# A change to a kernel

A Trainium2 kernel in raw Bass. Each change is traced through the code before it is run; then its result is given, and at the end why.

## The inputs

From the reference program:

~~~python
D_MODEL = 1024
BATCH = 1
SEQ = 256
DEPTH = 1
GROUP_HEADS = 4
HEAD_DIM = 64
GROUP_WIDTH = GROUP_HEADS * HEAD_DIM
N_GROUPS = 4
D_MIX = N_GROUPS * GROUP_WIDTH
IN_SIZES = (GROUP_WIDTH, GROUP_WIDTH, GROUP_WIDTH, GROUP_WIDTH, GROUP_HEADS, GROUP_HEADS, GROUP_WIDTH, GROUP_WIDTH, GROUP_WIDTH, GROUP_WIDTH, GROUP_WIDTH, GROUP_WIDTH, GROUP_WIDTH, GROUP_WIDTH, GROUP_WIDTH, GROUP_WIDTH)
N_IN = sum(IN_SIZES)
MLSTM_F_OFFSET = 4 * GROUP_WIDTH + GROUP_HEADS
MLSTM_CHUNK = 64
HGRN_CHUNK = 64
SCONV_WIDTH = 3
MOBA_BLOCK = 256
MOBA_TOPK = 3
MOBA_QCHUNK = 32
REL_BUCKETS = 32
REL_MAX_DIST = 128
N_MEM = 256
CROSS_HEADS = 4
CROSS_HEAD_DIM = 128
CROSS_WIDTH = CROSS_HEADS * CROSS_HEAD_DIM
D_FF = 2816
FFN_CONV_WIDTH = 3
RMS_EPS = 1e-6
NEG_BIG = -1e30
FOX_HEADS = 8
NSA_HEADS = 8
NSA_GROUPS = 2
NSA_HPG = NSA_HEADS // NSA_GROUPS
BRANCH_WIDTH = 512
N_BRANCH = 2
N_NSA_BRANCH = 3
ROPE_DIM = HEAD_DIM // 4
ROPE_THETA = 500000.0
Q_BLOCK = 128
CMP_LEN = 32
def setup_inputs(seed=0):
    out = dict(first_inputs(seed))
    for name, value in second_inputs(seed + 1).items():
        if name != "x":
            out[name + "_2"] = value
    return out
def setup_inputs(seed=0):
    import zlib
    import numpy as np
    out = dict(_drawn_inputs(seed))
    spreads = {}
    factors = {'mlstm_norm': 3.443,
     'hgrn_norm': 3.324,
     'ffn_conv_b': 8.0,
     'norm_mix_2': 8.0,
     'fox_f_bias_2': 64.0,
     'nsa_cmp_pos_2': 8.0,
     'norm_ffn_2': 8.0,
     'peer_u_2': 2.932,
     'norm_final_2': 8.122}
    for name, (base, spread) in spreads.items():
        noise = np.random.default_rng([zlib.crc32(name.encode()), seed]).standard_normal(out[name].shape)
        drawn = base * np.exp(spread * noise) if base else spread * noise
        out[name] = jnp.asarray(drawn.astype(out[name].dtype))
    for name, factor in factors.items():
        out[name] = (out[name] * factor).astype(out[name].dtype)
    return out
~~~

## The kernel

This version passes the check below. Parts that the changes do not touch are left out, as marked.

~~~python
from contextlib import ExitStack
import numpy as np
import concourse.bass as bass
from concourse import mybir
P = 128
T = 256
NT = T // P
DM = 1024
KC = DM // P
PC = 1024
NR = 4
NB = 4
# ... lines 13 to 18 left out
NKEY = 128
PH = 8
TOPK = 16
NE = NKEY * NKEY
# ... lines 23 to 28 left out
GW = 256
O_MQ, O_MK, O_MV, O_MO = 0, GW, 2 * GW, 3 * GW
O_GI, O_GF = 4 * GW, 4 * GW + 4
O_C = 4 * GW + 8
O_CB, O_CC, O_CH, O_AQ, O_AK, O_AV, O_HQ, O_HF, O_HI, O_HG = (O_C + k * GW for k in range(10))
# ... lines 34 to 50 left out
COLS = {}
_at = 0
for _name, _w in [("b1", 18), ("bi", 1), ("bf", 1), ("g_mix", 8), ("g_mem", 8), ("g_cross", 8), ("g_ffn", 8),
                  ("g_mix2", 8), ("g_ffn2", 8), ("sconv", 6), ("lb", 2), ("fconv", 66), ("fb", 22), ("foxb", 1), ("rel", 4), ("w2k", 128), ("w2v", 64), ("wg1", 64), ("wg2", 256), ("pos", 64)]:
    COLS[_name] = (_at, _w)
    _at += _w
NCOLS = _at
# ... lines 58 to 73 left out
ROUTES_AT = (36, 68)
EXP_AT = (28, 60)
AHEAD_TABLE = 32
AHEAD = ROUTES_AT[1] + AHEAD_TABLE
EB = E0 + AHEAD
EC = EB + AHEAD
REST = NKEY - AHEAD
NPIECE = E0 + 2 * NKEY
def piece_u(n):
    return E0 + n if n < AHEAD else EC + max(2 * (n - AHEAD) - 1, 0)
def piece_v(n):
    return EB + (n + 2) % AHEAD if n < AHEAD else EC + min(2 * (n - AHEAD) + 2, 2 * REST - 1)
# ... lines 86 to 206 left out
def build(nc, a):
    with ExitStack() as ctx:
        sems = {}
        def S(name):
            if name not in sems:
                sems[name] = ctx.enter_context(nc.semaphore(name))
            return sems[name]
# ... lines 214 to 216 left out
        small = sb("small", 0, 160)
        wide = max(-(-NCOLS // 8) * 8, 3 * T)
        columns = sb("cols", 160, wide)
        cols = columns[:, 0:NCOLS]
        at = 160 + wide
        fixc = sb("fixc", at, 256)
# ... lines 223 to 230 left out
        gwh, gwl = sb("gwh", at, 320, F32R), sb("gwl", at + 320, 320, F32R)
# ... lines 232 to 242 left out
            def take(self, n):
                at, self.at = self.at, self.at + -(-n // 8) * 8
                assert self.at <= AREA, (self.at, AREA)
                return area[:, at:at + n]
        def K(name, lo=0, n=None):
            at, w = CONST[name]
            if at < 256:
                return fixc[:, at + lo:at + (w if n is None else lo + n)]
            at -= 256
            return const[:, at + lo:at + (w if n is None else lo + n)]
        def C(name, lo=0, n=1):
            at, _ = COLS[name]
            return cols[:, at + lo:at + lo + n]
        ident = K("ident")
        pl = Place(0)
# ... lines 258 to 261 left out
        gain = pl.take(DM)
# ... lines 263 to 274 left out
        r1 = pl.take(4 * NT * GW).rearrange("p (k t n) -> p k t n", k=4, t=NT)
        RR = {"hi": r1[:, 0], "av": r1[:, 1], "mo": r1[:, 2], "hg": r1[:, 3]}
        rows1 = pl.take(7 * GW)
# ... lines 278 to 282 left out
        ya = pl.take(NT * GW).rearrange("p (t n) -> p t n", t=NT)
# ... lines 284 to 286 left out
        hm = pl.take(NT * GW).rearrange("p (t n) -> p t n", t=NT)
        ho = pl.take(NT * GW).rearrange("p (t n) -> p t n", t=NT)
# ... lines 289 to 291 left out
        hk = pl.take(512)
        memr = area[:, pl.at - NT * DM:pl.at].rearrange("p (t d) -> p t d", t=NT)
        pad = pl.take(2 * 258).rearrange("p (k t) -> p k t", k=2)
        oc = hgD
        relv = gain[:, 0:512]
        sel4 = pl.take(512).rearrange("p (h t) -> p h t", h=4)
        cqT = t1[:, 0:4]
        pl = Place(stage)
        hidh, hidl = (z.rearrange("p (k t) -> p k t", k=FC) for z in split("hid", pl, FC * T))
        ht = pl.take(T)
        gpad = pl.take(2 * 258).rearrange("p (k t) -> p k t", k=2)
        fa = pl.take(2 * T).rearrange("p (k t) -> p k t", k=2)
        pl = Place(stage)
        fox = pl.take(16 * T).rearrange("p (s h t) -> p s h t", s=2, h=8)
        foxh = fox.rearrange("p s (c e) t -> p s c e t", e=2)
        t2 = pl.take(6 * T).rearrange("p (k t) -> p k t", k=6)
        nqT, kkT = t2[:, 0:4], t2[:, 4:6]
        kc2 = pl.take(4 * T).rearrange("p (j g t) -> p j g t", j=2, g=2)
        kw = pl.take(2 * 16 * 2 * NCMP).rearrange("p (j l n g) -> p j l n g", j=2, l=16, n=NCMP)
        kwh, kwl = (z.rearrange("p (j l n) -> p j l n", j=2, l=16) for z in split("kw", pl, 2 * 16 * 2 * NCMP))
        fv = pl.take(NT * 512).rearrange("p (t n) -> p t n", t=NT)
        vv = pl.take(NT * 256).rearrange("p (t n) -> p t n", t=NT)
        ng = pl.take(NT * 24).rearrange("p (t n) -> p t n", t=NT)
        rt = pl.take(2 * 512).rearrange("p (b n) -> p b n", b=2)
        gates2 = rt[:, 0, 0:T]
        cb = pl.take(6 * T).rearrange("p (k t) -> p k t", k=6)
        chid = pl.take(64).rearrange("p (j n) -> p j n", j=2)
        ckc = pl.take(96).rearrange("p (k n) -> p k n", k=3)
        cvr = pl.take(128).rearrange("p (g d) -> p g d", g=2)
        ofox = pl.take(NT * 512).rearrange("p (t n) -> p t n", t=NT)
        onsa = pl.take(NT * 512).rearrange("p (t n) -> p t n", t=NT)
        ott = pl.take(512)
        crow = ott[0:2 * NCMP].rearrange("p (j s n) -> p j s n", j=2, s=2)
        mg = pl.take(NT * 2 * DM).rearrange("p (t b n) -> p t b n", t=NT, b=2)
        pl = Place(stage)
        pqT = pl.take(16 * T).rearrange("p (k t) -> p k t", k=16)
        keys = pl.take(16 * NKEY).rearrange("p (k n) -> p k n", k=16)
        ps = pl.take(NT * 16 * NKEY).rearrange("p (t k n) -> p t k n", t=NT, k=16)
        top = pl.take(16 * TOPK).rearrange("p (k n) -> p k n", k=16)
        topi = pl.take(16 * TOPK).rearrange("p (k n) -> p k n", k=16)
        best = pl.take(PH * TOPK).rearrange("p (h n) -> p h n", h=PH)
        besti = pl.take(PH * TOPK).rearrange("p (h n) -> p h n", h=PH)
        part = pl.take(2 * PH * TOPK).rearrange("p (k h n) -> p k h n", k=2, h=PH)
        pick = pl.take(PH * TOPK * TOPK).rearrange("p (h k j) -> p h k j", h=PH, k=TOPK)
        cand = pick.rearrange("p h k j -> p h (k j)")
# ... lines 337 to 343 stand in the diff
        gel = pl.take(4 * T).rearrange("p (r t) -> p r t", r=4)
        ch, cl = (z.rearrange("p (r t) -> p r t", r=2) for z in split("coef", pl, 2 * T))
        pl = Place(free)
        hot = pl.take(2 * 2 * 4 * NKEY).rearrange("p (b s q n) -> p b s q n", b=2, s=2, q=4)
        hm3 = hm.rearrange("p t (h d) -> p t h d", h=4)
        relvec = nc.dram_tensor("relvec", [4, P, 512], F32).ap()
        xkeep = nc.dram_tensor("xkeep", [P, NT * DM], F32).ap()
        ahead = nc.dram_tensor("ahead", [AHEAD, P, T], F32).ap()
        ss, rms_x, rms, rstd = small[:, 0:4], small[:, 4:6], small[:, 6:8], small[:, 8:10]
        lbw = small[:, 10:18]
        hnm, hnr = (small[:, 18:26], small[:, 134:142]), (small[:, 26:34], small[:, 142:150])
        amx = small[:, 36:68].rearrange("p (b n) -> p b n", b=4)
        asum = small[:, 68:100].rearrange("p (b n) -> p b n", b=4)
        ars = small[:, 100:108]
        rc = small[:, 108:124].rearrange("p (q t h) -> p q t h", q=2, t=2)
        den = small[:, 124:132]
        wsum, wrec, wneg = small[:, 134:142], small[:, 142:150], small[:, 150:158]
        eps = small[:, 158:159]
        bank_ready = [S(f"bank{b}_ready") for b in range(NB)]
        def got(eng, name):
            n = JOB[name]
            eng.wait_ge(bank_ready[n % NB], n // NB + 1)
            return ring[:, n % NB, :]
        def stepper(eng, chain):
            counts = {}
            def link(ins, name=chain):
                counts[name] = counts.get(name, 0) + 1
                ins.then_inc(S(name), 1)
                eng.wait_ge(S(name), counts[name])
            return link
        block = ctx.enter_context(nc.Block())
        npiece = NPIECE
# ... lines 376 to 382 stand in the diff
            for q in range(min(NR, npiece)):
                load(q, q)
            sp.dma_start(const, a["consts"][:, 256:NCONST]).then_inc(S("ld_masks"), 16)
            rounds = npiece // NR - 1
            if rounds > 0:
                with sp.Fori(0, rounds) as i:
                    for b in range(NR):
                        sp.wait_ge(S("lo_ready"), NR * i + b + 1)
                        load(NR * i + NR + b, b)
# ... lines 392 to 398 stand in the diff
                sp.dma_start(a["out"][0, t * P:(t + 1) * P], x[:, t, :]).then_inc(S("stored"), 16)
            sp.wait_ge(S("stored"), 16 * NT)
        @block.tensor
        def _(pe):
            mm = nc.tensor.matmul
            def bank(name):
                n = JOB[name]
                if n >= NB:
                    _, sem, value = JOBS[n - NB]
                    pe.wait_ge(S(sem), value)
                return ring[:, n % NB, :]
            def done(ins, name):
                ins.then_inc(bank_ready[JOB[name] % NB], 1)
            fences = [0]
            def fence(ins):
                fences[0] += 1
                ins.then_inc(S("pe_fence"), 1)
                pe.wait_ge(S("pe_fence"), fences[0])
            def piece(key, k):
                q = 2 * SLOT_AT[key] + k
                pe.wait_ge(S("lo_ready"), q + 1)
                return q, q % NR
            def mm3(out, w, x, first, last, q=0):
                ins = mm(out, w[0], x[0], start=first, stop=False)
                if q > 0:
                    ins.then_inc(S("piece_free"), 1)
                mm(out, w[0], x[1], start=False, stop=False)
                return mm(out, w[1], x[0], start=False, stop=last)
            def part(b, f):
                return f(hi[:, b, :]), f(lo[:, b, :])
            X2 = (XH, XL)
            def norm_T(k):
                banks = [bank(("xn", k, j)).rearrange("p (i t) -> p i t", i=2) for j in range(4)]
                for t in range(NT):
                    for c in range(KC):
                        if c % 4 == 0:
                            pe.wait_ge(S("xn_ready"), 2 * (NT * k + t) + 1 + c // 4)
                        ins = nc.tensor.transpose(banks[c // 2][:, c % 2, t * P:(t + 1) * P], xn[:, t, c * P:(c + 1) * P],
                                                  ident)
                        if t and c % 2:
                            done(ins, ("xn", k, c // 2))
            def proj_fresh(name, key, k):
# ... lines 441 to 610 left out
            pe.wait_ge(S("ld_const"), 16)
# ... lines 612 to 651 left out
            gw1 = tuple(z[:, 0:64].rearrange("p (c n) -> p c n", c=KC) for z in (gwh, gwl))
# ... lines 653 to 737 left out
            for i, key in enumerate(T2):
# ... lines 739 to 742 left out
                if i == 0:
                    gw2 = tuple(z[:, 64:320].rearrange("p (c n) -> p c n", c=KC) for z in (gwh, gwl))
# ... lines 745 to 843 left out
            def routes_T(t):
# ... lines 845 to 847 left out
                for k in range(3):
                    ins = nc.tensor.transpose(turned_routes[:, k, :], rout[:, k, :], ident)
                ins.then_inc(S("routes_turned"), 1)
            pe.nop().then_inc(S("early_gelu"), 2)
# ... lines 852 to 863 left out
            pe.nop().then_inc(S("hot_used"), 2)
            for t in range(NT):
                with pe.Fori(AHEAD_TABLE // 8 * t, AHEAD_TABLE // 8 * (t + 1)) as i:
                    for j in range(8):
# ... lines 868 to 870 left out
                        for k in range(4):
                            ins = mm(ring[:, j % NB, k * NKEY:(k + 1) * NKEY], hot[:, j % 2, 0, k, :],
# ... lines 873 to 877 left out
            pe.wait_ge(S("early_gelu"), AHEAD + 2)
            pe.nop().then_inc(S("ex_used"), 2)
# ... lines 880 to 882 left out
                for c in range(KC):
                    w = part(r, lambda z: z[:, c * P:(c + 1) * P])
                    ins = mm(ring[:, b, 0:T], w[0], XH[:, c, :], start=c == 0, stop=False)
                    if c == 0:
                        ins.then_inc(S("piece_free"), 1)
                    mm(ring[:, b, 0:T], w[0], XL[:, c, :], start=False, stop=False)
                    ins = mm(ring[:, b, 0:T], w[1], XH[:, c, :], start=False, stop=c == KC - 1)
                ins.then_inc(S("ex_hidden"), 1)
            def spread(n, b, q, r, start=False, stop=False):
                pe.wait_ge(S("lo_ready"), q + 1)
                pe.wait_ge(S("ex_coef"), n + 3)
                for t in range(NT):
                    tok = slice(t * P, (t + 1) * P)
                    for n_ in range(2):
                        v = part(r, lambda z: z[:, n_ * 512:(n_ + 1) * 512])
                        o = acc[:, t, n_, :]
                        ins = mm(o, ch[:, b % 2, tok], v[0], start=start, stop=False, skip_group_check=not start)
                        if (t, n_) == (0, 0):
                            ins.then_inc(S("piece_free"), 1)
                        mm(o, ch[:, b % 2, tok], v[1], start=False, stop=False, skip_group_check=True)
                        ins = mm(o, cl[:, b % 2, tok], v[0], start=False, stop=stop)
                    if stop:
                        ins.then_inc(S("acc_ready"), 1)
                if not stop:
                    ins.then_inc(S("ex_used"), 1)
            for b in range(EU):
                spread(b, b, EB + b, (EB + b) % NR, start=b == 0)
            with pe.Fori(1, AHEAD // EU) as i:
                for b in range(EU):
                    spread(EU * i + b, b, EU * i + (EB + b), (EB + b) % NR)
            hidden(EC, EC % NR, 0)
            with pe.Fori(0, REST // EU - 1) as i:
                for b in range(EU):
                    q = 2 * b + 1
                    hidden(EC + q + 2 * EU * i, (EC + q) % NR, (b + 1) % EU)
                    spread(EU * i + (AHEAD + b), b, EC + q + 1 + 2 * EU * i, (EC + q + 1) % NR)
            for n in range(NKEY - EU, NKEY):
                if n < NKEY - 1:
                    hidden(piece_u(n + 1), piece_u(n + 1) % NR, (n + 1) % EU)
                spread(n, n % EU, piece_v(n), piece_v(n) % NR, stop=n == NKEY - 1)
        @block.scalar
        def _(act):
# ... lines 925 to 931 stand in the diff
                link(A(out[:, t:t + 1], at, ACT.Sqrt, scale=1.0 / DM, bias=eps), "rms")
            def x_roots(resid):
                for t in range(NT):
                    act.wait_ge(S("resid" if t else "resid_first"), resid)
                    root_of(x[:, t, :], t, rms_x)
            def acc_roots(use):
                root_ready()
                for t in range(NT):
                    act.wait_ge(S("acc_ready"), NT * (use - 1) + t + 1)
                    root_of(accf[:, t, :], t, rms, "acc_squared")
            def round_piece(q, r):
                act.wait_ge(S(f"raw{r}"), 16 * (q // NR + 1) if isinstance(q, int) else q[1])
                if not isinstance(q, int) or q >= NR:
                    act.wait_ge(S("piece_free"), (q if isinstance(q, int) else q[0]) - NR + 1)
                A(hi[:, r, :], raw[:, r, :], ACT.Copy).then_inc(S("hi_ready"), 1)
            def feed(key):
                q = 2 * SLOT_AT[key] + 2
                for q in (q, q + 1):
                    if q < npiece:
                        round_piece(q, q % NR)
            def norm_T(k, g):
                for j in range(4):
                    b = got(act, ("xn", k, j)).rearrange("p (i t) -> p i t", i=2)
                    for i in range(2):
                        c = 2 * j + i
                        ins = A(XH[:, c, :], b[:, i, :], ACT.Copy, scale=C(g, c))
                    link(ins, "xnh_ready")
            def turned(name, c):
                b = got(act, name).rearrange("p (c t) -> p c t", c=2)
                link(A(XH[:, c:c + 2, :], b, ACT.Copy), "xh_ready")
            def copy_job(name, dst, sem, func=ACT.Copy):
                b = got(act, name)
                link(A(dst, b[:, 0:dst.free_size()] if dst.ndim == 2 else
                       b.rearrange("p (k t) -> p k t", k=2)[:, :, 0:dst.shape[2]], func), sem)
            def merge_copy(j):
                act.wait_ge(S("merge_done"), j + 1)
                link(A(mg[:, :, j // 4, (j % 4) * 256:(j % 4) * 256 + 256],
                       acc[:, j % 4 // 2, j % 2, :].rearrange("p (t n) -> p t n", t=2), ACT.Copy), "merge_gated")
            def attention(units, u0):
                for i in range(len(units) + 1):
                    if i < len(units):
                        u = u0 + i
                        kind, t, heads, n = UNITS[u]
                        act.wait_ge(S("att_max"), u + 1)
                        for k in range(len(heads)):
                            ins = A(attP[:, u % 2, k * n:(k + 1) * n], attS[:, u % 2, k * n:(k + 1) * n], ACT.Exp,
                                    bias=amx[:, u % 4, k:k + 1], accum_out=asum[:, u % 4, k:k + 1])
                        link(ins, "att_exp")
                    if units is ATT3 and i == 0:
                        link(A(cvr[0:NCMP].rearrange("p g d -> p (g d)"), got(act, ("cv2",))[0:NCMP, 0:P], ACT.Copy),
                             "cv2_done")
                    if units is ATT1:
                        kind, k = name = MEM[i]
                        feed(name)
                        copy_job(name, ckT[:, 2 * k:2 * k + 2, :] if kind == "ck" else cv[:, :, 256 * k:256 * k + 256],
                                 "ckv_copied")
                    halves = merge_halves(i) if units is ATT3 else []
                    for j, t in halves:
                        if t == 0:
                            feed(("merge", j))
                    if i >= 1:
                        u = u0 + i - 1
                        kind, t, heads, n = UNITS[u]
                        b = got(act, ("turn", u))
                        k = min(n, P)
                        m = len(heads) * n // k * P
                        if u >= 2:
                            got(act, ("pv", u - 2))
                        link(A(attT[0:k, u % 2, 0:m], b[0:k, 0:m], ACT.Copy), "att_turned")
                    for j, t in halves:
# ... lines 1002 to 1022 stand in the diff
            def input_copy(i):
                name = T1[i][0]
                b = got(act, ("T1", i)).rearrange("p (k t) -> p k t", k=2)
                func = {"hf": ACT.Sigmoid, "hq": ACT.Silu}.get(name, ACT.Identity)
                A(TT[name][:, 0, :], b[:, 0, :], func, bias=C("b1", 2 * i))
                link(A(TT[name][:, 1, :], b[:, 1, :], func, bias=C("b1", 2 * i + 1)), "t1_copied")
            def level_exp(lv):
                act.wait_ge(S("hg_d"), lv)
                link(A(hgD[:, lv % 2, :], hgD[:, lv % 2, :], ACT.Exp), "hg_e")
            def mlstm_exp(u):
                act.wait_ge(S("ml_arg"), u + 1)
                link(A(EW[:, u % 2, :], EW[:, u % 2, :], ACT.Exp), "ml_exp")
            feed(IN1[0])
            input_copy(0)
            feed(IN1[1])
            b = got(act, ("gate",)).rearrange("p (k t) -> p k t", k=2)
            link(A(gi[0:4, 0, :], b[0:4, 0, :], ACT.Identity, bias=C("bi")[0:4]))
            link(A(gi[0:4, 1, :], b[0:4, 1, :], ACT.Identity, bias=C("bf")[0:4]), "gates_copied")
            link(A(gi[0:4, 2, :], gi[0:4, 1, :], ACT.Abs))
            link(A(gi[0:4, 2, :], gi[0:4, 2, :], ACT.Exp, scale=-1.0))
            link(A(gi[0:4, 2, :], gi[0:4, 2, :], ACT.Ln, bias=1.0), "ml_ln")
            input_copy(1)
            act.wait_ge(S("lb_shift"), 1)
            link(A(lbw[:, 2:4], lbw[:, 0:2], ACT.Exp), "lb_exp")
            link(A(relv[0:4, :], got(act, ("bias",))[0:4, :], ACT.Copy), "relvec_copied")
            act.dma_start(relvec, relv[0:4, :].unsqueeze(1).to_broadcast([4, P, 512])).then_inc(S("relvec_out"), 16)
            feed(IN1[2])
            act.wait_ge(S("hg_f"), 1)
            link(A(hgX[:, 1, :], hgX[:, 0, :], ACT.Ln), "hg_ln")
            input_copy(2)
            feed(IN1[3])
            act.wait_ge(S("ml_rows"), 1)
            link(A(gi[0:4, 3, :], gi[0:4, 7, :], ACT.Exp, scale=-1.0), "ml_em")
            level_exp(1)
            input_copy(3)
            for n in range(4, 11):
                feed(IN1[n])
                level_exp(n - 2)
                if n < len(T1):
                    input_copy(n)
            feed(IN1[11])
            act.wait_ge(S("relvec_out"), 16)
            for h in range(4):
                for tt, tile_, n in ((0, rel0, 128), (1, rel1, 256)):
                    act.dma_start(tile_[:, h, :], bass.AP(relvec.tensor, h * P * 512 + 255 - tt * P, [[511, P], [1, n]])
                                  ).then_inc(S("ld_rel"), 16)
            load_gain(0, gain)
# ... lines 1070 to 1078 left out
            for k in range(2):
                act.wait_ge(S("hn_ms"), k + 1)
                link(A(hnr[k], hnm[k], ACT.Sqrt), "hn_rt")
# ... lines 1082 to 1088 left out
            load_gain(1, gain)
# ... lines 1090 to 1100 left out
            load_gain(2, gain)
            norm_T(3, "g_ffn")
            act.wait_ge(S("gpad_zero"), 1)
            for f in range(FC + 1):
                if f < FC:
                    feed(("up", f))
                    b = got(act, ("up", f))
                    link(A(gpad[:, f % 2, 2:258], b[:, 0:T], ACT.Copy), "ff_gate")
# ... lines 1109 to 1118 left out
            for i in range(7):
# ... lines 1120 to 1127 left out
                if i < 4:
                    b = got(act, ("T2", i)).rearrange("p (k t) -> p k t", k=2)
                    c = 2 * (i % 2)
                    A(foxh[0:HD, i // 2, c:c + 2, 0, :], b[0:HD], ACT.Copy)
                    link(A(foxh[HD:P, i // 2, c:c + 2, 1, :], b[HD:P], ACT.Copy), "t2_copied")
                else:
                    copy_job(("T2", i), t2[:, 2 * i - 8:2 * i - 6, :], "t2_copied")
                if i == 1:
                    link(A(ng, got(act, ("ngT",))[:, 0:64].rearrange("p (t n) -> p t n", t=NT)[:, :, 8:32], ACT.Copy), "ng_ready")
            for j, name in enumerate((("kc",), ("vc",))):
                feed(name)
                b = got(act, name).rearrange("p (k t) -> p k t", k=2)
                A(kc2[0:HD, j, :, :], b[0:HD], ACT.Copy)
                A(kc2[HD:P, j, :, T - 1:T], b[HD:P, :, T - 1:T], ACT.Copy)
                link(A(kc2[HD:P, j, :, 0:T - 1], b[HD:P, :, 1:T], ACT.Copy), "t2_copied")
# ... lines 1143 to 1149 left out
            link(A(crow.rearrange("p j s n -> p (j s n)"), got(act, ("crow",))[0:2 * NCMP], ACT.Copy), "crow_copied")
# ... lines 1151 to 1157 left out
            link(A(ckc[:, 0, 0:30], got(act, ("ck2",))[:, 0:30], ACT.Copy), "ck2_done")
# ... lines 1159 to 1165 left out
            for i in range(4):
                link(A(XH[:, 4 * (i % 2):4 * (i % 2) + 4, i // 2 * P:(i // 2 + 1) * P],
                       got(act, ("mT", i)).rearrange("p (c t) -> p c t", c=4), ACT.Copy), "mTh_ready")
# ... lines 1169 to 1178 left out
            for t in range(NT):
                for q in range(4):
                    b = got(act, ("ps", t, q))
                    link(A(ps[:, t, 4 * q:4 * q + 4, :].rearrange("p k n -> p (k n)"), b, ACT.Copy), "ps_copied")
# ... lines 1183 to 1185 left out
            def activate_ahead(m, k, i):
# ... lines 1187 to 1191 left out
                act.dma_start(ahead[bass.ds(n, 1)].rearrange("o p t -> (o p) t"), early[:, k % 2, :]
                              ).then_inc(S(f"early_out{k % 2}"), 16)
            for k in range(2):
                act.nop().then_inc(S(f"early_out{k}"), 16)
# ... lines 1196 to 1203 left out
                    link(A(best, best, ACT.Exp), "best_exp")
            act.wait_ge(S("hot_ready"), 1)
            act.wait_ge(S("x_out"), 16)
            act.nop().then_inc(S("tabled"), 4)
            with act.Fori(0, AHEAD_TABLE // 4) as i:
                for j in range(4):
                    round_ahead(ROUTES_AT[1] + j, i)
                    for q in (2 * j, 2 * j + 1):
                        g = 8 * i + q
                        act.wait_ge(S("hot_used"), g + 3)
                        A(table[:, bass.ds(4 * g, 4), :], ring[:, q % NB, :].rearrange("p (t n) -> p t n", t=4),
                          ACT.Copy).then_inc(S("tabled"), 1)
                    activate_ahead(ROUTES_AT[1] + j, j, i)
            def activate(n, b):
                act.wait_ge(S("ex_hidden"), n - (AHEAD - 1))
                act.wait_ge(S("ex_coef"), n - 1)
                A(gel[:, b, :], ring[:, b, 0:T], ACT.Gelu).then_inc(S("ex_gelu"), 1)
            for k in range(2):
                act.wait_ge(S(f"early_out{k}"), 16 * (AHEAD // 2 + 1))
            act.wait_ge(S("hot_used"), T // 4 + 2)
            def gel_load(n, b):
                act.dma_start(gel[:, b, :], ahead[bass.ds(n - 2, 1)].rearrange("o p t -> (o p) t")
                              ).then_inc(S(f"gel_in{b}"), 16)
            for n in range(2, 6):
                gel_load(n, n % EU)
            for n in range(EU):
                round_piece(EB + n + 2, (EB + n + 2) % NR)
            with act.Fori(1, AHEAD // EU - 1) as i:
                for b in range(EU):
                    act.wait_ge(S("ex_coef"), EU * i + b + 1)
                    gel_load(EU * i + b + 2, (b + 2) % EU)
                    q = EB + b + 2
                    round_piece((q + EU * i, 16 * (q // NR + 1) + 16 * (EU // NR) * i), q % NR)
            for n in range(AHEAD - EU, AHEAD):
                if n + 2 < AHEAD:
                    act.wait_ge(S("ex_coef"), n + 1)
                    gel_load(n + 2, (n + 2) % EU)
                round_piece(EB + n + 2, (EB + n + 2) % NR)
            with act.Fori(0, REST // EU - 1) as i:
                for b in range(EU):
                    q = EC + 2 * b + 2
                    round_piece((q + 2 * EU * i, 16 * (q // NR + 1) + 16 * (2 * EU // NR) * i), q % NR)
# ... lines 1246 to 1251 stand in the diff
                    round_piece(q, q % NR)
# ... lines 1253 to 1260 stand in the diff
        def _(pool):
            G = nc.gpsimd
            pool.wait_ge(S("acc_ready"), NT * 3)
            for s in range(2):
                G.memset(foxh[HD:P, s, :, 0, :], 0.0).then_inc(S("fox_zero"), 1)
                G.memset(foxh[0:HD, s, :, 1, :], 0.0).then_inc(S("fox_zero"), 1)
            pool.wait_ge(S("fox_zero"), 4)
            def heads(e):
                return ident[0:8, 0:8].rearrange("p (c e) -> p c e", e=2)[:, :, e].unsqueeze(2).to_broadcast([8, 4, T])
            def decays(k):
                return cb[0:8, k, :].unsqueeze(1).to_broadcast([8, 4, T])
            G.tensor_copy(foxh[64:72, 1, :, 0, :], heads(0)).then_inc(S("fox_rows"), 1)
            G.tensor_copy(foxh[0:8, 1, :, 1, :], heads(1)).then_inc(S("fox_rows"), 1)
            G.tensor_copy(foxh[96:104, 0, :, 0, :], heads(0)).then_inc(S("fox_rows"), 1)
            G.tensor_copy(foxh[32:40, 0, :, 1, :], heads(1)).then_inc(S("fox_rows"), 1)
            pool.wait_ge(S("fox_decay"), 1)
            G.tensor_copy(foxh[64:72, 0, :, 0, :], decays(4)).then_inc(S("fox_rows"), 1)
            G.tensor_copy(foxh[0:8, 0, :, 1, :], decays(4)).then_inc(S("fox_rows"), 1)
            G.tensor_copy(foxh[96:104, 1, :, 0, :], decays(5)).then_inc(S("fox_rows"), 1)
            G.tensor_copy(foxh[32:40, 1, :, 1, :], decays(5)).then_inc(S("fox_rows"), 1)
        @block.vector
        def _(dve):
            link = stepper(dve, "dve_step")
            V = nc.vector
            tt, ts, stt = V.tensor_tensor, V.tensor_scalar, V.scalar_tensor_tensor
            roots = [0]
            def inverse(t, src):
                roots[0] += 1
                dve.wait_ge(S("rms"), roots[0])
                link(V.reciprocal(rstd[:, t:t + 1], src[:, t:t + 1]))
            def normed(src, root):
                for t in range(NT):
                    inverse(t, root)
                    for h in range(2):
                        half = slice(h * DM // 2, (h + 1) * DM // 2)
                        ins = ts(xn[:, t, half], src[:, t, half], rstd[:, t:t + 1], None, ALU.mult)
                        ins.then_inc(S("xn_ready"), 1)
            def rest_norm(k, g):
                for j in range(4):
                    b = got(dve, ("xn", k, j)).rearrange("p (i t) -> p i t", i=2)
                    dve.wait_ge(S("xnh_ready"), 4 * k + j + 1)
                    for i in range(2):
# ... lines 1303 to 1319 left out
            def post_norm(use):
                dve.wait_ge(S("ld_gain"), 16 * use)
                for t in range(NT):
                    dve.wait_ge(S("acc_squared"), NT * (use - 1) + t + 1)
                    link(tt(tmp, accf[:, t, :], gain, ALU.mult), "acc_free")
# ... lines 1325 to 1327 left out
            def attention(units, u0):
                for i in range(len(units) + 2):
# ... lines 1330 to 1353 left out
                    if units is ATT1:
                        if i < len(MEM):
                            feed(MEM[i])
                        if i == 0:
                            head_norm(0, hm, rows1[:, 5 * GW:6 * GW], RR["mo"])
                        if i == 1:
                            head_norm(1, ho, rows1[:, 6 * GW:7 * GW], RR["hg"])
# ... lines 1361 to 1393 left out
            def head_norm(k, src, g, gates):
# ... lines 1395 to 1398 left out
                link(tt(src, src, g.unsqueeze(1).to_broadcast([P, NT, GW]), ALU.mult))
                dve.wait_ge(S("gates_ready"), 1)
                link(tt(src, src, gates, ALU.mult), "hn_done")
            link(V.memset(eps, EPS), "eps_ready")
            normed(x, rms_x)
            dve.wait_ge(S("ld_cols"), 16)
# ... lines 1405 to 1407 left out
            dve.wait_ge(S("gwh_ready"), 1)
            gw = cols[:, COLS["wg1"][0]:COLS["wg1"][0] + 320]
            link(tt(gwl, gw, gwh.bitcast(F32), ALU.subtract), "gw_split")
            normed(memr, rms)
            dve.wait_ge(S("ld_const"), 16)
# ... lines 1413 to 1475 left out
            def row_copy(i):
                name = R1[i][0]
                b = got(dve, ("R1", i)).rearrange("p (t n) -> p t n", t=2)
                bias = rows1[:, i * GW:(i + 1) * GW]
# ... lines 1480 to 1484 left out
                else:
                    link(tt(RR[name], b, bias.unsqueeze(1).to_broadcast([P, NT, GW]), ALU.add), "r1_copied")
# ... lines 1487 to 1492 left out
            dve.wait_ge(S("ld_rows1"), 16)
# ... lines 1494 to 1543 left out
            for t in range(NT):
                link(V.tensor_copy(ho[:, t, :], got(dve, ("hO", t))[:, 0:GW]), "hg_out")
# ... lines 1546 to 1654 left out
            dve.nop().then_inc(S("acc_free"), NT)
# ... lines 1656 to 1664 left out
            def routes_T(t):
                dve.wait_ge(S("routes_turned"), t + 1)
                link(V.tensor_copy(rT[:, :, t * P:(t + 1) * P], turned_routes), "rT_copied")
            for t in range(NT):
# ... lines 1669 to 1696 left out
                for h in range(PH):
                    ins = tt(cand[:, h, :].rearrange("p (a b) -> p a b", a=TOPK),
                             top[:, 2 * h, :].unsqueeze(2).to_broadcast([P, TOPK, TOPK]),
                             top[:, 2 * h + 1, :].unsqueeze(1).to_broadcast([P, TOPK, TOPK]), ALU.add)
                    spent(0.42)
                link(ins)
                for h in range(PH):
# ... lines 1704 to 1706 left out
                for h in range(PH):
# ... lines 1708 to 1711 left out
                for h in range(PH):
# ... lines 1713 to 1715 left out
                for h in range(PH):
# ... lines 1717 to 1720 left out
                link(tt(best, best, wneg.unsqueeze(2).to_broadcast([P, PH, TOPK]), ALU.add), "best_ready")
# ... lines 1722 to 1724 left out
                for side in range(2):
                    link(tt(pick.rearrange("p h k j -> p (h k) j"),
                            part[:, side].rearrange("p h k -> p (h k)").unsqueeze(2).to_broadcast([P, P, TOPK]),
                            K("iota16").unsqueeze(1).to_broadcast([P, P, TOPK]), ALU.is_equal))
                    spent(2.2)
                    num = topi.rearrange("p (h s) n -> p h s n", s=2)[:, :, side, :]
                    link(tt(pick, pick, num.unsqueeze(2).to_broadcast([P, PH, TOPK, TOPK]), ALU.mult))
                    spent(2.2)
                    link(V.tensor_reduce(rout[:, side, :], pick.rearrange("p h k j -> p (h k) j"), AX.X, ALU.add))
# ... lines 1734 to 1738 left out
                link(tt(rout[:, 2, :].rearrange("p (h k) -> p h k", h=PH), best,
                        wrec.unsqueeze(2).to_broadcast([P, PH, TOPK]), ALU.mult), "routes")
            for q in range(made, E0 + ROUTES_AT[1] + 1):
                remainder(q, q % NR)
            for t in range(NT):
                with dve.Fori(AHEAD_TABLE // 8 * t, AHEAD_TABLE // 8 * (t + 1)) as i:
                    for j in range(8):
                        dve.wait_ge(S("hot_used"), 8 * i + j + 1)
                        for k in range(4):
                            def at(r):
                                return rT[:, r, bass.ds(32 * i + (4 * j + k), 1)]
                            ts(hot[:, j % 2, 0, k, :], K("iota"), at(0), at(2), ALU.is_equal, ALU.mult)
                        tt(hot[:, j % 2, 1], K("iota").unsqueeze(1).to_broadcast([P, 4, NKEY]),
                           rT[:, 1, bass.ds(32 * i + 4 * j, 4)].unsqueeze(2).to_broadcast([P, 4, NKEY]), ALU.is_equal
                           ).then_inc(S("hot_ready"), 1)
                        if j % 2:
                            q = E0 + ROUTES_AT[1] + j // 2 + 1
                            remainder(q + 4 * i, q % NR)
                if t == 0:
                    routes_T(1)
            remainder(EB + 1, (EB + 1) % NR)
            dve.wait_ge(S("tabled"), T // 4 + 4)
            dve.nop().then_inc(S("ex_coef"), 2)
            def coefficients(n, b, g=None, column=None):
                g = gel[:, b, :] if g is None else g
                tt(g, g, table[:, :, bass.ds(n if column is None else column, 1)].rearrange("p t o -> p (t o)"), ALU.mult).then_inc(S("ex_step"), 1)
                dve.wait_ge(S("ex_step"), 2 * n + 1)
                dve.wait_ge(S("ex_used"), n + 1)
                V.tensor_copy(ch[:, b % 2, :], g).then_inc(S("ex_step"), 1)
                dve.wait_ge(S("ex_step"), 2 * n + 2)
                tt(cl[:, b % 2, :], g, ch[:, b % 2, :].bitcast(F32), ALU.subtract).then_inc(S("ex_coef"), 1)
            for b in range(EU):
                if b < 2:
                    dve.wait_ge(S(f"early_out{b}"), 16 * (AHEAD // 2 + 1))
                    coefficients(b, b, early[:, b, :], AHEAD - 2 + b)
                else:
                    dve.wait_ge(S(f"gel_in{b}"), 16)
                    coefficients(b, b, None, b - 2)
                remainder(EB + b + 2, (EB + b + 2) % NR)
            with dve.Fori(1, AHEAD // EU) as i:
                for b in range(EU):
                    dve.wait_ge(S(f"gel_in{b}"), 16 * i + 16 * (b // 2))
                    coefficients(EU * i + b, b, None, EU * i + b - 2)
                    q = EB + b + 2
                    remainder(q + EU * i, q % NR)
            with dve.Fori(0, REST // EU - 1) as i:
                for b in range(EU):
                    q = EC + 2 * b + 2
                    remainder(q + 2 * EU * i, q % NR)
                    dve.wait_ge(S("ex_gelu"), EU * i + b + 1)
                    coefficients(EU * i + (AHEAD + b), b)
                    remainder(q + 1 + 2 * EU * i, (q + 1) % NR)
            for n in range(NKEY - EU, NKEY):
                q = EC + 2 * (n - AHEAD) + 2
                if n < NKEY - 1:
                    remainder(q, q % NR)
                dve.wait_ge(S("ex_gelu"), n - AHEAD + 1)
                coefficients(n, n % EU)
# ... lines 1797 to 1803 stand in the diff
                link(tt(x[:, t, :], x[:, t, :], accf[:, t, :], ALU.add), "resid" if t else "resid_first")
            dve.wait_ge(S("ld_gain"), 64)
            for t in range(NT):
                inverse(t, rms_x)
                link(stt(out=x[:, t, :], in0=x[:, t, :], scalar=rstd[:, t:t + 1], in1=gain,
                         op0=ALU.mult, op1=ALU.mult), "out_rows")
def constants():
    c = np.zeros((P, NCONST), np.float32)
    def put(name, v):
        at, w = CONST[name]
        c[:v.shape[0], at:at + w] = v.reshape(v.shape[0], w)
    p = np.arange(P)
    put("ident", np.eye(P, dtype=np.float32))
    t = (np.arange(NT)[None, :] * P + p[:, None])[:, :, None]
    put("maskR", np.where(np.arange(T)[None, None, :] <= t, 0.0, NEG).astype(np.float32))
    put("maskT", np.where(np.arange(T)[None, :] >= p[:, None], 0.0, NEG).astype(np.float32))
    u = np.arange(512)
    dist = u - 255
    n = np.maximum(dist, 1).astype(np.float32)
    large = 16 + (np.log(n / np.float32(16)) / np.float32(np.log(8.0)) * np.float32(16)).astype(np.int32)
    bucket = np.where(np.maximum(dist, 0) < 16, np.maximum(dist, 0), np.minimum(large, 31))
    oh = np.zeros((33, 512), np.float32)
    for j in range(512):
        d = 255 - j
        if d < 0:
            oh[32, j] = 1.0
        else:
            oh[bucket[d + 255], j] = 1.0
    put("oh", oh)
    s_, t_ = p[:, None], p[None, :]
    lv = np.zeros((P, 8, P), np.float32)
    lv[:, 0] = np.eye(P)
    for k in range(1, 8):
        B = 2 ** k
        lv[:, k] = (s_ // B == t_ // B) & (s_ % B < B // 2) & (t_ % B >= B // 2)
    put("lvl", lv)
    put("reset", np.broadcast_to((np.arange(512) % 64 != 0).astype(np.float32), (P, 512)))
    inv = np.power(np.float32(500000.0), -np.arange(0, 16, 2, dtype=np.float32) / np.float32(16))
    def rope(pos):
        ang = pos.astype(np.float32)[:, None] * inv[None, :]
        cos, sin = np.ones((P, len(pos)), np.float32), np.zeros((P, len(pos)), np.float32)
        for g in range(2):
            for half in range(2):
# ... lines 1847 to 1867 left out
def layout(inp):
    f = {k: np.asarray(v) for k, v in inp.items()}
    w1, w2 = f["w_in"][0], f["w_in_2"][0]
    def chunked(w, cols):
        w = w[:, cols]
# ... lines 1873 to 1924 left out
    u = f["peer_u_2"][0].reshape(NKEY, NKEY, KC, P).transpose(1, 3, 2, 0).reshape(NKEY, P, PC)
    v = f["peer_v_2"][0].reshape(NKEY, NKEY, DM).transpose(1, 0, 2)
    ws[[piece_u(n) for n in range(NKEY)]] = u
    ws[[piece_v(n) for n in range(NKEY)]] = v
    cols = np.zeros((P, NCOLS), np.float32)
    def put(name, v):
        at, w = COLS[name]
        cols[:v.shape[0], at:at + w] = v.reshape(v.shape[0], w)
# ... lines 1933 to 1935 left out
    put("b1", np.concatenate([col(b[o:o + GW]) for _, o in T1], axis=1))
# ... lines 1937 to 1948 left out
    put("wg1", chunked(w1, span(O_GI, 8)))
    put("wg2", chunked(w2, np.concatenate([span(Q_FL, 8), span(Q_GATE, 24)])))
    rows1 = np.concatenate([b[o:o + GW] for _, o in R1] + [f["mlstm_norm"][0], f["hgrn_norm"][0]])
    gains = np.stack([f["norm_mix_post"][0], f["norm_cross_post"][0], f["norm_ffn_post"][0], f["norm_final_2"]])
    keys = f["peer_subkeys_2"][0].transpose(3, 0, 1, 2).reshape(P, -1)
    return {"x": f["x"], "mem": f["mem"], "consts": constants(), "cols": cols, "wstream": ws,
            "rows1": rows1, "gains": gains, "keys": keys}
# ... lines 1956 to 1965 left out
~~~

## The check

Each version is built for the chip and then run in the instruction-level simulator with its race detector on. The run must end, and the outputs must be finite and agree with the reference within bounds. A version can fail by a data race, a semaphore race, a deadlock, NaN or inf, wrong values, a read of memory that it has not written, or a refusal by the build. The simulator fills memory that was never written with NaN and refuses most reads of bytes that still belong to an earlier tile.

## Change 1, to the kernel above

~~~diff
--- before.py
+++ after.py
@@ -337,7 +337,7 @@
         rout = pl.take(3 * PH * TOPK).rearrange("p (k n) -> p k n", k=3)
         turned_routes = acc[:, 0, 1, 0:3 * P].rearrange("p (k t) -> p k t", k=3)
         pl = Place(0)
-        table = pl.take(T * NKEY).rearrange("p (t j) -> p t j", t=T)
+        table = pl.take(T * NKEY).rearrange("p (j t) -> p t j", t=T)
         EU = 4
         rT = columns[:, 0:3 * T].rearrange("p (k t) -> p k t", k=3)
         free = pl.at
@@ -376,7 +376,6 @@
         @block.sync
         def _(sp):
             sp.dma_start(x[:, 0, :], a["x"][0, 0:P]).then_inc(S("ld_x0"), 16)
-            sp.dma_start(cols, a["cols"]).then_inc(S("ld_cols"), 16)
             sp.dma_start(fixc, a["consts"][:, 0:256]).then_inc(S("ld_const"), 16)
             def load(q, b):
                 sp.dma_start(raw[:, b, :], a["wstream"][q]).then_inc(S(f"raw{b}"), 16)
@@ -392,7 +391,7 @@
             for q in range(NR + max(rounds, 0) * NR, npiece):
                 sp.wait_ge(S("lo_ready"), q - NR + 1)
                 load(q, q % NR)
-            sp.wait_ge(S("x_wanted"), 1)
+            sp.wait_ge(S("ex_coef"), AHEAD + 2)
             sp.dma_start(x.rearrange("p t d -> p (t d)"), xkeep).then_inc(S("x_back"), 16)
             for t in range(NT):
                 sp.wait_ge(S("out_rows"), t + 1)
@@ -925,7 +924,7 @@
             link = stepper(act, "act_step")
             A = nc.scalar.activation
             def root_ready():
-                link(A(small[:, 159:160], fixc[:, 0:1], ACT.Sqrt))
+                link(A(small[:, 159:160], eps, ACT.Sqrt))
             def root_of(src, t, out, sem="act_step"):
                 at = ss[:, t:t + 1] if out is rms else ss[:, NT + t:NT + t + 1]
                 link(A(squared, src, ACT.Square, accum_out=at), sem)
@@ -1002,21 +1001,21 @@
                         if t:
                             merge_copy(j)
             act.dma_start(x[:, 1, :], a["x"][0, P:T]).then_inc(S("ld_x1"), 16)
-            act.dma_start(rows1, bass.AP(a["rows1"].tensor, 0, [[0, P], [1, 7 * GW]])).then_inc(S("ld_rows1"), 16)
+            act.dma_start(cols, a["cols"]).then_inc(S("ld_cols"), 16)
             def load_gain(k, dst):
                 act.dma_start(dst, bass.AP(a["gains"].tensor, k * DM, [[0, P], [1, DM]])).then_inc(S("ld_gain"), 16)
-            act.dma_start(memr, a["mem"].rearrange("o (t p) d -> p (o t) d", p=P)).then_inc(S("ld_mem"), 16)
-            act.wait_ge(S("ld_const"), 16)
+            act.wait_ge(S("eps_ready"), 1)
             root_ready()
-            act.wait_ge(S("eps_ready"), 1)
             for t in range(NT):
                 act.wait_ge(S(f"ld_x{t}"), 16)
                 root_of(x[:, t, :], t, rms_x)
-            act.wait_ge(S("ld_cols"), 16)
-            link(A(gwh, cols[:, COLS["wg1"][0]:COLS["wg1"][0] + 320], ACT.Copy), "gwh_ready")
+            act.dma_start(memr, a["mem"].rearrange("o (t p) d -> p (o t) d", p=P)).then_inc(S("ld_mem"), 16)
+            act.dma_start(rows1, bass.AP(a["rows1"].tensor, 0, [[0, P], [1, 7 * GW]])).then_inc(S("ld_rows1"), 16)
             for q in range(2):
                 round_piece(q, q)
+            act.wait_ge(S("ld_cols"), 16)
             norm_T(0, "g_mix")
+            link(A(gwh, cols[:, COLS["wg1"][0]:COLS["wg1"][0] + 320], ACT.Copy), "gwh_ready")
             act.wait_ge(S("ld_mem"), 16)
             for t in range(NT):
                 root_of(memr[:, t, :], t, rms)
@@ -1246,6 +1245,8 @@
                     activate(EU * i + (AHEAD + b), b)
                     q += 1
                     round_piece((q + 2 * EU * i, 16 * (q // NR + 1) + 16 * (2 * EU // NR) * i), q % NR)
+            act.wait_ge(S("ex_coef"), AHEAD + 2)
+            load_gain(3, gain)
             for n in range(NKEY - EU, NKEY):
                 q = EC + 2 * (n - AHEAD) + 2
                 if n < NKEY - 1:
@@ -1253,8 +1254,6 @@
                 activate(n, n % EU)
                 if n < NKEY - 1:
                     round_piece(q + 1, (q + 1) % NR)
-            act.wait_ge(S("x_wanted"), 1)
-            load_gain(3, gain)
             root_ready()
             x_roots(5)
         @block.gpsimd
@@ -1797,7 +1796,6 @@
                 if n < NKEY - 1:
                     remainder(q + 1, (q + 1) % NR)
             dve.wait_ge(S("ex_coef"), NKEY + 2)
-            dve.nop().then_inc(S("x_wanted"), 1)
             dve.wait_ge(S("x_back"), 16)
             for t in range(NT):
                 dve.wait_ge(S("acc_ready"), NT * 6 + t + 1)
~~~

### Trace

1. Hunks in order.
- `table`: `(t j)` becomes `(j t)`. The shape stays [P, 256, 128]; t-step 1, j-step 256.
- sync: the `cols` DMA leaves.
- sync: `x_back` waits `ex_coef >= AHEAD + 2`, not `x_wanted`.
- `root_ready` reads `eps`, not `fixc`.
- scalar start: `cols` DMA added; `memr`, `rows1` and the `gwh` copy move later; the `ld_const` wait goes.
- scalar end: `load_gain(3, gain)` moves before the last four experts.
- vector: the `x_wanted` increment goes.

2. Start-up. Does anything read `cols` early? The scalar engine waits `ld_cols` before `norm_T(0, "g_mix")`, and so before its later `gwh` copy; the vector engine keeps its own wait. `eps` is written by `link(V.memset(eps, EPS), "eps_ready")`, and `act.wait_ge(S("eps_ready"), 1)` now precedes `root_ready()`. Closed.

3. Can the moved `gwh` copy deadlock? `norm_T(0)` needs PE transposes, which need `xn_ready` from `normed(x, rms_x)`. That comes before the vector engine's `gwh_ready` wait. Jobs 0 to 3 need no bank release. Closed. `memr` is still awaited through `ld_mem` before its roots, `rows1` through `ld_rows1`.

4. End-up. AHEAD = 68 + 32 = 100. Ahead coefficients read columns 98, 99, then n - 2: 0, 1, ..., 97. Two nop counts plus 100 coefficients give `ex_coef` 102, so columns 0..99 (words 0..25599) are then finished. Expert 100 reads words 25600..25855; expert 127 ends at 32767. If `x` and `gain` lie below 25600, their early loads miss live columns. `x` is allocated in left-out lines. `gain` is taken from `Place(0)` after four left-out lines, so its exact base is not printed. The increment follows the table read through the `ex_step` waits, so that order holds.

5. Does the earlier scalar wait hang? After six trips `activate(123)` has already required `ex_coef >= 122`; 102 is met. The sync wait is met too. No printed wait on `x_wanted` remains. Closed.

6. Column read: `table[:, :, bass.ds(n,1)]` is 256 words of step 1. The scalar write for group g covers tokens 4g..4g+3 in every column: steps 1 and 256, legal SBUF output. Does that scattered write hit anything still live?

7. Footprint by group. Before, group g filled words 512g..512g+511, so groups 0..31 covered 0..16383. Now group 0 writes words 256j..256j+3 for all j up to 32515; groups 0..31 write the lower half of each 256-word column throughout 0..32767.

8. What shares that range? Routing buffers start at `stage`: `pqT` 4096, `keys` 2048, `ps` 4096, `top` 256, `topi` 256, `best` 128, `besti` 128, `part` 256, `pick` 2048, total 13312. Then comes `rout`, 384 words. `stage` is set in left-out lines; if it follows `x` (2048) and `gain` (1024), it is at least 3072, so `rout` starts at 16384 or later: just beyond the first half of the old fill. In the new layout any 384-word span below 32768 contains words of tokens 0..127.

9. When is `rout` last read? PE `routes_T(t)` transposes `rout[:, k, :]`. The vector engine runs `routes_T(1)` only after its first-half loop: `if t == 0: routes_T(1)`. The PE loop is likewise split by t, though its printed body has no other use of t beyond the bounds; the PE call itself is left out. The split points to the matching place, after group 31.

10. Trip by hand under that placement. The vector engine writes the t = 1 `rout`, then makes `hot_ready` 1. The scalar engine passes `hot_ready >= 1`; group 0 needs `hot_used >= 3`, two nop counts plus one PE group. It writes table words inside `rout` before the PE has turned the t = 1 routes. Group 31 needs `hot_used >= 34`, exactly PE group 31 complete; the PE then goes on to the transposes. Nothing shown orders that scalar write against the PE read. The Trainium skill's architecture page says engines run in parallel and order only through semaphores. Earlier groups also replace route words.

11. Would the old fill have been safe there? Group 32 needed `hot_used >= 35`, after PE group 32 and so after the transposes. The new layout loses that spacing. If the PE turned t = 1 before the loop, `hot_used` would close this suspicion; that is the remaining doubt.

12. Forecast: the early reload looks sound, but the transposed table is likely to write into `rout` while the second token half is still to be turned. A data race between scalar writes and PE reads should be met first, with wrong routes behind it.

Verdict before the run: it fails with a data race (chance of passing: 36 in 100).

### Result

The version failed with a data race.

~~~text
RaceCondition: Single-core race (core 0)
READ(sb_area_59) without proper synchronization with prior op WRITE(sb_area_59) which is Activation instruction #852, but this READ is only synchronized with Activation instructions through #849.
Prior Instruction I-8560 : ACT Activation out=[dt.float32@sb_area_59_set:R[Activation_tmp_8558][[35000, 128], [1, 4], [256, 128]]] in=[dt.float32@ring_set:[[2048, 128], [1, 512]], 0, 1, 0] func=ActivationFunctionType.Copy  update:S[tabled]++1
Current Instruction I-5993 :  PE Matmult out=[dt.float32@acc_set+640:[[2048, 128], [1, 128]]] in=[dt.float32@sb_fixc_51_set:[[256, 128], [1, 128]], dt.float32@sb_area_59_set+26224:[[35000, 128], [1, 128]]] start_tensor_calc=True stop_tensor_calc=True is_transpose=True tile_size=(128, 128) tile_position=(0, 0) 
~~~

## Trying a fix

Step 10 found this fault. `acc+640` is `turned_routes` k = 1, read from `rout` at 26224 = 102 * 256 + 112, so the unordered `[1, 4], [256, 128]` write there is group 28. Ordering alone cannot save overwritten routes; `rout` needs words of tokens 128 to 255.

~~~diff
--- before.py
+++ after.py
@@ -335,8 +335,9 @@
         pick = pl.take(PH * TOPK * TOPK).rearrange("p (h k j) -> p h k j", h=PH, k=TOPK)
         cand = pick.rearrange("p h k j -> p h (k j)")
-        rout = pl.take(3 * PH * TOPK).rearrange("p (k n) -> p k n", k=3)
+        rout_at = -(-pl.at // T)
         turned_routes = acc[:, 0, 1, 0:3 * P].rearrange("p (k t) -> p k t", k=3)
         pl = Place(0)
         table = pl.take(T * NKEY).rearrange("p (j t) -> p t j", t=T)
+        rout = table[:, P:T, rout_at:rout_at + 3].rearrange("p t k -> p k t")
         EU = 4
         rT = columns[:, 0:3 * T].rearrange("p (k t) -> p k t", k=3)
~~~

The three route rows become the upper halves of columns 102 to 104, words 26240 to 26879, beyond `pick`, which ends at 26096. Groups 0 to 31 cannot touch them; group 32 still needs `hot_used >= 35`, after the likely place of the t = 1 transposes. Each row keeps step 1. Risks are an older user of the new words, a left-out use of `rout` that needs it contiguous, and a fault hidden in the early reloads. A pass is likely. Chance of passing: 86 in 100.

The patched version passed the check.

The run confirms that `rout` is safe in words that groups 0 to 31 do not write; the patched version was not run on a chip. The patch cures the overlap, adds no wait and keeps the new layout.

"is group 28" guesses at left-out lines: groups 29 to 31 write that slice too. "Ordering alone cannot" fails for transposes put before the fill. "`rout` needs words of tokens 128 to 255" is too narrow: free words outside `table` would do.

## Why change 1 failed

Two tiles may share words only if, word by word, the last read of the one's value comes before the write of the other that replaces it; the message and, in the Trainium skill's overview, the rule that engines order only by semaphores decide the case. Before the change, the first half of the fill stayed in words 0 to 16383, below `rout`. A chip would be harmed too: ordered early groups already overwrite route words (not run).

The trace in hindsight. The forecast before the run was right. Steps 8 to 10 decided it: the strided fill reaches `rout` before the t = 1 transposes.

In step 10, "Nothing shown orders that scalar write against the PE read" speaks of group 31, named just before it, and it holds: group 31 writes words 26236 to 26239, inside the slice that the PE reads. An early group such as group 0 is ordered before that read: the message orders the read after the Activation instructions through #849, by PE waits that are not printed, and group 0 comes well before those. It damages route words in order and is not the reported race.

The base of `rout` and the PE's `routes_T` call rested on left-out lines. The message settles that the overlap and the late read are real. The patched version keeps the early `x` and `gain` loads and passes, so step 4's doubt closes for the simulator.

To carry over. When a view of a shared buffer is transposed, recompute which words each loop trip writes, and check them against every other tile in that buffer that is still to be read when that trip runs.
